# A change to a kernel

A Trainium2 kernel in Tile. Each change is traced through the code before it is run; then its result is given, and at the end why.

## The inputs

From the reference program:

~~~python
D_MODEL = 1024
BATCH = 1
SEQ = 256
DEPTH = 2
N_MIXERS = 2
HEAD_DIM = 64
MIX_WIDTH = D_MODEL
MEM_HEADS = 4
MEM_WIDTH = MEM_HEADS * HEAD_DIM
TOK_WIDTH = MIX_WIDTH - MEM_WIDTH
MEM_LEN = 256
S5_GROUP_CH = 16
S5_GROUPS = TOK_WIDTH // S5_GROUP_CH
S5_STATE = 64
DT_MIN = 0.001
DT_MAX = 0.1
MOBA_HEADS = TOK_WIDTH // HEAD_DIM
MOBA_BLOCK = 256
MOBA_TOPK = 3
Q_CHUNK = 32
FFN_HIDDEN = -(-(8 * D_MODEL) // (3 * 256)) * 256
N_S5_LAYERS = (DEPTH + 1) // 2
N_MOBA_LAYERS = DEPTH // 2
RMS_EPS = 1e-6
NEG_INF = -1e30
kernel_name = "hybrid_s5_moba_memory_trunk"
~~~

The reference program's inputs, by name, type and shape:

~~~text
x: float32 [1, 256, 1024]
mem: float32 [1, 256, 1024]
mem_norm_g: float32 [1024]
w_mem_kv: float32 [1024, 512]
mix_norm_g: float32 [2, 1024]
s5_w_in: float32 [1, 1024, 1024]
s5_lambda_re: float32 [1, 48, 64]
s5_lambda_im: float32 [1, 48, 64]
s5_log_dt: float32 [1, 48]
s5_b_re: float32 [1, 48, 64, 16]
s5_b_im: float32 [1, 48, 64, 16]
s5_c_re: float32 [1, 48, 16, 64]
s5_c_im: float32 [1, 48, 16, 64]
s5_d: float32 [1, 768]
s5_w_glu: float32 [1, 768, 768]
s5_b_glu: float32 [1, 768]
moba_w_in: float32 [1, 1024, 2560]
w_out: float32 [2, 1024, 1024]
ffn_norm_g: float32 [2, 1024]
w_gate: float32 [2, 1024, 2816]
w_up: float32 [2, 1024, 2816]
w_down: float32 [2, 2816, 1024]
final_norm_g: float32 [1024]
~~~

## The kernel

This version passes the check below.

~~~python
import math
from contextlib import ExitStack
import numpy as np
import concourse.bass as bass
import concourse.tile as tile
from concourse import mybir
F32 = mybir.dt.float32
F32R = mybir.dt.float32r
I32 = mybir.dt.int32
AF = mybir.ActivationFunctionType
ALU = mybir.AluOpType
AX = mybir.AxisListType
PSUM = bass.MemoryType.PSUM
P = 128
D = 1024
KT = D // P
T = 256
HID = 2816
FT = HID // P
NPAIR = 24
NG = 48
CH = 4
NCH = T // CH
HEADS = 12
MEMH = 4
EPS = 1e-6
BIG = 1e33
MAGIC = 12582912.0
SLOPES = [float(np.float32(2.0 ** (-8.0 * (n + 1) / HEADS))) for n in range(HEADS)]
C_ID = 0
C_MASK = 128
C_SGN = 130
C_E = 131
C_J = 163
C_N = 227
UNIT = 4
NU = NPAIR // UNIT
G_MEM, G_MIX0, G_MIX1, G_FFN0, G_FFN1, G_FIN = (8 * i for i in range(6))
P_BG = 48
P_D = 54
P_LR = 78
P_LI = 126
P_DT = 174
P_N = 222
def f32(ap):
    return ap.bitcast(F32)
class Trunk:
    def __init__(self, ctx, tc, I, O):
        self.ctx, self.tc, self.nc, self.I, self.O = ctx, tc, tc.nc, I, O
        self.chunks, self.loaded, self.queue = [], [], []
        self.n_load = 0
    def pool(self, ctx, name, bufs=1, **k):
        return ctx.enter_context(self.tc.tile_pool(name=name, bufs=bufs, reuse_waits="tile", **k))
    def rings(self, ctx, nm, raw, hi):
        self.raw, self.whi, self.wlo = (self.pool(ctx, nm + k, n) for k, n in
                                        (("raw", raw), ("hi", hi), ("lo", hi)))
        self.n_raw = raw
    def banks(self, ctx, nm, **banks):
        for k, n in banks.items():
            setattr(self, "ps_" + k, self.pool(ctx, nm + k, n, space=PSUM))
    def bank(self, kind):
        return getattr(self, "ps_" + kind).tile([P, 512], F32, tag=kind, name=kind)
    def plan(self, name, idx, shape, eng="av"):
        self.chunks.append((name, idx, shape, eng))
    def load_w(self, n=1):
        for _ in range(n):
            if self.n_load < self.stop:
                name, idx, (a, b), eng = self.chunks[self.n_load]
                self.n_load += 1
                raw = self.raw.tile([P, a * b], F32, tag="raw", name="raw")
                self.nc.sync.dma_start(out=raw, in_=self.I[name][idx])
                self.loaded.append((raw, b, eng))
    def split_w(self):
        nc = self.nc
        if not self.loaded:
            self.load_w()
        if not self.loaded:
            return
        raw, b, eng = self.loaded.pop(0)
        n = raw.shape[1]
        hi = self.whi.tile([P, n], F32R, tag="whi", name="whi")
        lo = self.wlo.tile([P, n], F32R, tag="wlo", name="wlo")
        if eng[0] == "a":
            nc.scalar.activation(out=hi, in_=raw, func=AF.Copy)
        else:
            nc.gpsimd.tensor_scalar(hi, raw, 1.0, 0.0, op0=ALU.mult, op1=ALU.add)
        e = nc.vector if eng[1] == "v" else nc.gpsimd
        e.tensor_sub(out=lo, in0=raw, in1=f32(hi))
        self.queue.append((hi.rearrange("p (a b) -> p a b", b=b), lo.rearrange("p (a b) -> p a b", b=b)))
        if len(self.loaded) < self.n_raw:
            self.load_w()
    def weights(self, ahead=2):
        while len(self.queue) < 1 + ahead and (self.loaded or self.n_load < self.stop):
            self.split_w()
        hi, lo = self.queue.pop(0)
        return [(hi[:, k], lo[:, k]) for k in range(hi.shape[1])]
    def mm3(self, out, lhs, rhs, first=True, last=True):
        n = len(lhs)
        mm = self.nc.tensor.matmul
        for i, ((ah, al), (bh, bl)) in enumerate(zip(lhs, rhs)):
            mm(out, ah, bh, start=(first and i == 0), stop=False)
            mm(out, ah, bl, start=False, stop=False)
            mm(out, al, bh, start=False, stop=(last and i == n - 1))
    def square(self, sums, x, k):
        nc = self.nc
        if k == 0:
            sums.append(self.tmp.tile([P, T], F32, tag="acc", name="acc"))
            nc.scalar.activation(out=sums[0], in_=x, func=AF.Square)
            return
        s = self.tmp.tile([P, T], F32, tag="sq", name="sq")
        nc.scalar.activation(out=s, in_=x, func=AF.Square)
        if k == KT - 1:
            sums.append(s)
        else:
            nc.gpsimd.tensor_add(out=sums[0], in0=sums[0], in1=s)
    def rstd_col(self, sums, nm):
        nc, v = self.nc, self.nc.vector
        ps = self.bank("pv")
        for h in range(2):
            for i, s in enumerate(sums):
                nc.tensor.matmul(ps[:, h:h + 1], s[:, h * P:(h + 1) * P], self.ones[:, 0:1],
                                 start=(i == 0), stop=(i == len(sums) - 1))
        x = self.small.tile([P, 2], F32, tag="rs_v", name="rs_v")
        y = self.small.tile([P, 2], F32, tag=nm, name=nm)
        w = self.small.tile([P, 2], F32, tag="rs_w", name="rs_w")
        v.tensor_scalar(x, ps[:, 0:2], 1.0 / D, EPS, op0=ALU.mult, op1=ALU.add)
        v.tensor_single_scalar(w.bitcast(I32), x.bitcast(I32), 1, op=ALU.arith_shift_right)
        v.tensor_scalar(y.bitcast(I32), w.bitcast(I32), -1, 1597463007, op0=ALU.mult, op1=ALU.add)
        for it in range(3):
            v.tensor_mul(w, y, y)
            v.scalar_tensor_tensor(w, x, -0.5, w, op0=ALU.mult, op1=ALU.mult)
            v.scalar_tensor_tensor(y, w, 1.5, y, op0=ALU.add, op1=ALU.mult)
        return y
    def rstd_row(self, rcol, nm, n=1, eighth=False):
        nc = self.nc
        d = self.tmp.tile([P, 2, P], F32, tag="diag", name="diag", bufs=1)
        for h in range(2):
            nc.vector.tensor_scalar_mul(d[:, h], self.ident, rcol[:, h:h + 1])
        ps = self.bank("pv")
        nc.tensor.matmul(ps[:, 0:T], self.ones, d.rearrange("p a b -> p (a b)"), start=True, stop=True)
        r = self.act.tile([P, n, T], F32, tag=nm, name=nm)
        for i in range(n):
            nc.scalar.activation(out=r[:, i], in_=ps[:, 0:T], func=AF.Copy)
        if eighth:
            r8 = self.act.tile([P, T], F32, tag=nm + "8", name=nm + "8")
            nc.scalar.activation(out=r8, in_=ps[:, 0:T], func=AF.Copy, scale=0.125)
            return r, r8
        return r
    def scaled(self, x, g, nm):
        nc = self.nc
        h = self.act.tile([P, T], F32R, tag=nm + "h", name=nm + "h")
        l = self.act.tile([P, T], F32R, tag=nm + "l", name=nm + "l")
        nc.scalar.activation(out=h, in_=x, func=AF.Copy, scale=g)
        nc.vector.scalar_tensor_tensor(l, x, g, f32(h), op0=ALU.mult, op1=ALU.subtract)
        return h, l
    def split(self, h, l, x):
        self.nc.scalar.activation(out=h, in_=x, func=AF.Copy)
        self.nc.vector.tensor_sub(out=l, in0=x, in1=f32(h))
    def gcol(self, off, k):
        return self.par[:, off + k:off + k + 1]
    def proj(self, xs, w, ps=None):
        ps = self.bank("mm")[:, :T] if ps is None else ps
        self.mm3(ps, w, xs)
        return ps
    def tok_part(self, ps, xs, part):
        w = self.weights()
        n = len(w)
        for h in range(2):
            t = slice(h * P, (h + 1) * P)
            self.mm3(ps[h], [(a[:, t], b[:, t]) for a, b in xs[part * n:part * n + n]], w, part == 0, part == 1)
    def v_evac(self, ps, rc, dst):
        nc = self.nc
        for h in range(2):
            o = ps[h].rearrange("p (a b) -> p a b", a=4)
            c = rc[:, h:h + 1]
            nc.scalar.activation(out=dst[:, h, :, 0], in_=o, func=AF.Copy, scale=c)
            nc.vector.scalar_tensor_tensor(dst[:, h, :, 1], o, c, f32(dst[:, h, :, 0]),
                                           op0=ALU.mult, op1=ALU.subtract)
    def qk_evac(self, pool, ps, r, nm, bufs, keep=False):
        if keep:
            t = pool.tile([P, T], F32, tag=nm + "f", name=nm + "f", bufs=bufs)
        else:
            t = self.tmp.tile([P, T], F32, tag="ev", name="ev")
        self.nc.vector.tensor_mul(t, ps, r)
        h = pool.tile([P, T], F32R, tag=nm + "h", name=nm + "h", bufs=bufs)
        l = pool.tile([P, T], F32R, tag=nm + "l", name=nm + "l", bufs=bufs)
        self.split(h, l, t)
        return h, l, t
    class Head:
        pass
    def mem_heads(self, out):
        hs = []
        for pr in range(2):
            for e in range(2):
                h = self.Head()
                h.slope, h.q, h.k, h.e = None, self.mq[pr], self.mk[pr], e
                h.vt, h.hd, h.out = self.mv, 2 * pr + e, out[pr]
                hs.append(h)
        return hs
    def moba_heads(self, p, q, k, vt, out):
        hs = []
        for e in range(2):
            h = self.Head()
            h.slope, h.q, h.k, h.e = SLOPES[2 * p + e], q, k, e
            h.vt, h.hd, h.out = vt, (2 * p + e) % 4, out
            hs.append(h)
        return hs
    def alibi(self, h):
        if h is not None and h.slope is not None:
            h.sb = self.ap.tile([P, 384], F32, tag="sb", name="sb", bufs=3)
            self.nc.gpsimd.tensor_scalar(h.sb, self.dist, -h.slope, 1.0, op0=ALU.mult, op1=ALU.mult)
    def lane(self, new, mid, old, kind="sc"):
        nc, v = self.nc, self.nc.vector
        mm = nc.tensor.matmul
        if new is not None:
            h = new
            r = slice(64 * h.e, 64 * h.e + 64)
            qh, ql, qf = h.q
            kh, kl, kf = h.k
            h.s = s = self.bank(kind)
            if h.slope is None:
                h.blocks = [(0, slice(0, T)), (1, slice(T, 2 * T))]
                h.order, h.n0 = [0, 2, 1, 3], 0
                for i, c in h.blocks:
                    t = slice(i * P, (i + 1) * P)
                    self.mm3(s[:, c], [(qh[r, t], ql[r, t])], [(kh[r], kl[r])])
            else:
                h.blocks = [(0, slice(0, P)), (1, slice(P, P + T))]
                h.order, h.n0 = [0, 1, 2], P
                mm(s[:, 0:P], qf[r, 0:P], kf[r, 0:P], start=True, stop=True)
                self.mm3(s[:, P:P + T], [(qh[r, P:T], ql[r, P:T])], [(kh[r], kl[r])])
        if mid is not None:
            h = mid
            n = len(h.order) * P
            tp = self.bank("tp")
            for i, c in enumerate(h.order):
                nc.tensor.transpose(tp[:, i * P:(i + 1) * P], h.p[:, c * P:(c + 1) * P], self.ident)
            h.ph = self.tmp.tile([P, 512], F32R, tag="ph", name="ph")
            h.pl = self.tmp.tile([P, 512], F32R, tag="pl", name="pl")
        if old is not None:
            h = old
            n = len(h.order) * P
            o = self.bank("pv")
            w = [h.vt[:, k, h.hd].rearrange("p a b -> p (a b)") for k in range(2)]
            mm(o[:, 0:T], w[0], h.ph[:, 0:T], start=True, stop=False)
            mm(o[:, 0:T], w[0], h.pl[:, 0:T], start=False, stop=False)
            mm(o[:, h.n0:T], w[1], h.ph[:, T:n], start=False, stop=False)
            mm(o[:, h.n0:T], w[1], h.pl[:, T:n], start=False, stop=True)
        if new is not None:
            h = new
            nm = self.small.tile([P, 2], F32, tag="nm", name="nm")
            if h.slope is None:
                src = h.s
                v.tensor_reduce(nm, src.rearrange("p (a b) -> p a b", a=2), axis=AX.X, op=ALU.max, negate=True)
            else:
                src = h.sb
                mx = self.small.tile([P, 2], F32, tag="mx", name="mx")
                for i, c in h.blocks:
                    v.tensor_tensor_reduce(out=src[:, c], in0=src[:, c], in1=h.s[:, c], scale=1.0, scalar=-3e38,
                                           op0=ALU.add, op1=ALU.max, accum_out=mx[:, i:i + 1])
                v.tensor_scalar_mul(nm, mx, -1.0)
            sm = self.small.tile([P, 2], F32, tag="sm", name="sm")
            h.p = self.tmp.tile([P, 512], F32, tag="p", name="p")
            for i, c in h.blocks:
                nc.scalar.activation(out=h.p[:, c], in_=src[:, c], func=AF.Exp, bias=nm[:, i:i + 1],
                                     accum_out=sm[:, i:i + 1])
        if mid is not None:
            h = mid
            n = len(h.order) * P
            nc.scalar.activation(out=h.ph[:, :n], in_=tp[:, :n], func=AF.Copy)
            v.tensor_sub(out=h.pl[:, :n], in0=tp[:, :n], in1=f32(h.ph[:, :n]))
        if new is not None:
            h = new
            ri = self.small.tile([P, 2], F32, tag="ri", name="ri")
            v.reciprocal(ri, sm)
            for i, c in h.blocks:
                v.tensor_scalar_mul(h.p[:, c], h.p[:, c], ri[:, i:i + 1])
        if old is not None:
            h = old
            r = slice(64 * h.e, 64 * h.e + 64)
            if h.e == 0:
                self.ot = self.tmp.tile([P, T], F32, tag="otile", name="otile")
            t = self.tmp.tile([P, T], F32, tag="ot", name="ot")
            nc.scalar.activation(out=t[r], in_=o[64:128, 0:T], func=AF.Copy)
            v.tensor_add(out=self.ot[r], in0=o[0:64, 0:T], in1=t[r])
            if h.e == 1:
                self.split(*h.out, self.ot)
    def st(self, *shape, keep=False):
        i = self._n = getattr(self, "_n", -1) + 1
        if shape == (5, NG) and not keep:
            self._w = getattr(self, "_w", -1) + 1
            return self.yp.tile([P, 5, NG], F32, name=f"st{i}", tag=f"y{self._w}")
        if not shape and not keep:
            k = self._s = getattr(self, "_s", -1) + 1
            if k < 10:
                if k % 5 == 0:
                    self._t = self.yp.tile([P, 5, NG], F32, name=f"st{i}", tag=f"y{4 + k // 5}")
                return self._t[:, k % 5]
        return self.s5s.tile([P, *(shape or (NG,))], F32, name=f"st{i}", tag=f"st{i}")
    def exp_front(self, x):
        nc, v = self.nc, self.nc.vector
        t, k, r, th = (self.st() for _ in range(4))
        v.tensor_scalar(t, x, 1.4426950408889634, MAGIC, op0=ALU.mult, op1=ALU.add)
        v.tensor_scalar(k, t, MAGIC, -127.0, op0=ALU.subtract, op1=ALU.max)
        v.tensor_scalar_min(k, k, 128.0)
        v.scalar_tensor_tensor(r, k, -0.693145751953125, x, op0=ALU.mult, op1=ALU.add)
        v.scalar_tensor_tensor(r, k, -1.42860682030941723e-06, r, op0=ALU.mult, op1=ALU.add)
        nc.scalar.activation(out=th, in_=r, func=AF.Tanh, scale=0.5)
        v.tensor_scalar(t.bitcast(I32), k, 127.0, 8388608.0, op0=ALU.add, op1=ALU.mult)
        return t, th
    def exp_back(self, t, th):
        v = self.nc.vector
        n, d = self.st(), self.st()
        v.tensor_scalar_add(n, th, 1.0)
        v.tensor_scalar(d, th, -1.0, 1.0, op0=ALU.mult, op1=ALU.add)
        v.reciprocal(d, d)
        v.tensor_mul(n, n, d)
        v.tensor_mul(n, n, t)
        return n
    def s5_coef(self):
        nc, v = self.nc, self.nc.vector
        par, con = self.par, self.con
        lr, li, ldt = par[:, P_LR:P_LR + NG], par[:, P_LI:P_LI + NG], par[:, P_DT:P_DT + NG]
        sgn = con[:, C_SGN:C_SGN + 1]
        self.halfpi, self.nsgn, self.sc2pi = (self.st(1, keep=True) for _ in range(3))
        PR, PI = self.st(5, NG, keep=True), self.st(5, NG, keep=True)
        self.PR, self.PI = PR, PI
        self.WR, self.WI = self.st(CH, NG, keep=True), self.st(CH, NG, keep=True)
        self.m4, self.f4 = self.st(keep=True), self.st(keep=True)
        e1 = self.exp_front(ldt)
        AR, AI = self.st(5, NG), self.st(5, NG)
        w1, w2 = self.st(5, NG), self.st(5, NG)
        v.memset(AR[:, 4], 1.0)
        v.memset(AI[:, 4], 0.0)
        v.memset(self.halfpi, math.pi / 2)
        v.tensor_scalar_mul(self.nsgn, sgn, -1.0)
        v.tensor_scalar_mul(self.sc2pi, sgn, -6.283185)
        yield
        dt = self.exp_back(*e1)
        x, th = self.st(), self.st()
        v.tensor_mul(x, lr, dt)
        v.tensor_mul(th, li, dt)
        e2 = self.exp_front(x)
        t, r, ab, sn, cs = (self.st() for _ in range(5))
        v.tensor_scalar(t, th, 1.0 / (2 * math.pi), MAGIC, op0=ALU.mult, op1=ALU.add)
        v.tensor_scalar_sub(t, t, MAGIC)
        v.scalar_tensor_tensor(r, t, -6.28125, th, op0=ALU.mult, op1=ALU.add)
        v.scalar_tensor_tensor(r, t, -1.9350051879882812e-03, r, op0=ALU.mult, op1=ALU.add)
        v.scalar_tensor_tensor(r, t, -3.01991598196757e-07, r, op0=ALU.mult, op1=ALU.add)
        v.tensor_scalar(r, r, 3.1415925, -3.1415925, op0=ALU.min, op1=ALU.max)
        nc.scalar.activation(out=ab, in_=r, func=AF.Abs)
        nc.scalar.activation(out=sn, in_=r, func=AF.Sin)
        nc.scalar.activation(out=cs, in_=ab, func=AF.Sin, scale=-1.0, bias=self.halfpi)
        v.tensor_scalar_mul(self.f4, r, 2.0 / math.pi)
        yield
        mag = self.exp_back(*e2)
        den, nr, fr, fi, u1, u2 = (self.st() for _ in range(6))
        v.tensor_mul(u1, mag, mag)
        v.tensor_mul(self.m4, u1, u1)
        v.tensor_mul(u1, lr, lr)
        v.tensor_mul(u2, li, li)
        v.tensor_add(den, u1, u2)
        v.reciprocal(den, den)
        v.tensor_mul(AR[:, 3], mag, cs)
        v.tensor_mul(AI[:, 3], mag, sn)
        yield
        def cmul(o, a, b):
            n = o.stop - o.start
            bc = lambda z: z[:, a:a + 1].to_broadcast([P, n, NG])
            p, q = w1[:, 0:n], w2[:, 0:n]
            v.tensor_mul(p, AR[:, b], bc(AR))
            v.tensor_mul(q, AI[:, b], bc(AI))
            v.tensor_sub(AR[:, o], p, q)
            v.tensor_mul(p, AR[:, b], bc(AI))
            v.tensor_mul(q, AI[:, b], bc(AR))
            v.tensor_add(AI[:, o], p, q)
        cmul(slice(2, 3), 3, slice(3, 4))
        cmul(slice(0, 2), 2, slice(2, 4))
        yield
        v.tensor_scalar_add(nr, AR[:, 3], -1.0)
        v.tensor_mul(u1, nr, lr)
        v.tensor_mul(u2, AI[:, 3], li)
        v.tensor_add(u1, u1, u2)
        v.tensor_mul(fr, u1, den)
        v.tensor_mul(u1, AI[:, 3], lr)
        v.tensor_mul(u2, nr, li)
        v.tensor_sub(u1, u1, u2)
        v.tensor_mul(fi, u1, den)
        yield
        bc = lambda a: a[:, None, :].to_broadcast([P, 5, NG])
        v.tensor_mul(w1, AR, bc(fr))
        v.tensor_mul(w2, AI, bc(fi))
        v.tensor_sub(PR, w1, w2)
        v.tensor_mul(w1, AR, bc(fi))
        v.tensor_mul(w2, AI, bc(fr))
        v.tensor_add(w1, w1, w2)
        v.tensor_scalar_mul(PI, w1, sgn)
        yield
        for i in range(CH):
            v.tensor_scalar_mul(self.WR[:, i], AR[:, CH - i], self.nsgn)
            v.tensor_copy(out=self.WI[:, i], in_=AI[:, CH - i])
        yield
    def s5_buffers(self):
        nc = self.nc
        t = lambda nm, n: [self.s5t.tile([P, 512], F32, name=f"{nm}{i}", tag=f"{nm}{i}") for i in range(n)]
        self.tm, self.dec, self.vin = t("tm", 3), t("dec", 2), t("vin", 2)
        gj = lambda a: a.rearrange("p (a b) -> p a b", b=NCH)
        for a in self.tm:
            nc.gpsimd.memset(a, 0.0)
        for a in self.dec + self.vin:
            nc.gpsimd.memset(gj(a)[:, :, 0:1], 0.0)
        self.dm = self.s5s.tile([32, NPAIR, 32], F32, name="dm", tag="dm")
        nc.gpsimd.tensor_mul(self.dm, self.con[0:32, C_E:C_E + 32][:, None, :].to_broadcast([32, NPAIR, 32]),
                             self.par[0:32, P_D:P_D + NPAIR][:, :, None].to_broadcast([32, NPAIR, 32]))
    def s5_load(self, b):
        u = self.unit[b] = self.Head()
        G = slice(2 * UNIT * b, 2 * UNIT * (b + 1))
        u.G = G
        u.b, u.c = [], []
        for i in range(2):
            for nm, l in (("b", u.b), ("c", u.c)):
                t = self.s5t.tile([P, 2 * UNIT, 16], F32, tag=f"{nm}{i}", name=f"{nm}{i}", bufs=2)
                self.nc.sync.dma_start(out=t, in_=self.I[nm][i][:, G])
                l.append(t)
    def new(self, tag, bufs, n=512):
        return self.s5t.tile([P, n], F32, tag=tag, name=tag, bufs=bufs)
    def s5_ab(self, b):
        v, g = self.nc.vector, self.nc.gpsimd
        u, U = self.unit[b], UNIT
        n = U * 5 * 32
        u.AB, m1, m2 = self.new("AB", 2, n), self.new("tA", 1, n), self.new("tB", 1, n)
        at = lambda a, gg: a.rearrange("p (q i g c) -> p q i g c", q=U, i=5, g=2)[:, :, :, gg]
        for gg in range(2):
            co = lambda a: (a[:, :, u.G].rearrange("p i (q g) -> p q i g", g=2)[:, :, :, gg]
                            [:, :, :, None].to_broadcast([P, U, 5, 16]))
            be = lambda a: (a.rearrange("p (q g) c -> p q g c", g=2)[:, :, gg][:, :, None, :]
                            .to_broadcast([P, U, 5, 16]))
            g.tensor_mul(at(m1, gg), be(u.b[0]), co(self.PR))
            v.tensor_mul(at(m2, gg), be(u.b[1]), co(self.PI))
        v.tensor_add(u.AB, m1, m2)
    def s5_wo(self, b):
        v, g, con = self.nc.vector, self.nc.gpsimd, self.con
        u, U = self.unit[b], UNIT
        u.wo, m1, m2 = self.new("wo", 4), self.new("tA", 1), self.new("tB", 1)
        gic = lambda a: a.rearrange("p (a i c) -> p a i c", i=CH, c=16)
        cw = lambda a: a[:, :, u.G].rearrange("p i a -> p a i")[:, :, :, None].to_broadcast([P, 2 * U, CH, 16])
        ce = lambda a: a[:, :, None, :].to_broadcast([P, 2 * U, CH, 16])
        g.tensor_mul(gic(m1), ce(u.c[0]), cw(self.WR))
        v.tensor_mul(gic(m2), ce(u.c[1]), cw(self.WI))
        v.tensor_sub(u.wo, m1, m2)
        u.rc, u.rs = self.new("rc", 4), self.new("rs", 4)
        g.tensor_mul(u.rc.rearrange("p (a b) -> p a b", b=NCH),
                     self.f4[:, u.G][:, :, None].to_broadcast([P, 2 * U, NCH]),
                     con[:, C_J:C_J + NCH][:, None, :].to_broadcast([P, 2 * U, NCH]))
        v.tensor_scalar(u.rs, u.rc, MAGIC, MAGIC, op0=ALU.add, op1=ALU.subtract)
        g.tensor_sub(u.rc, u.rc, u.rs)
    def s5_wp(self, b):
        nc = self.nc
        u, U = self.unit[b], UNIT
        ps = self.bank("tp")
        for q in range(U):
            nc.tensor.transpose(ps[:, q * P:(q + 1) * P], u.AB[:, q * 160:q * 160 + P], self.ident)
        u.wp, u.ws = self.new("wp", 2), self.new("ws", 2)
        nc.scalar.activation(out=u.wp, in_=ps, func=AF.Copy)
        hs = lambda a: a.rearrange("p (q h s) -> p q h s", q=U, h=2)
        for h in range(2):
            nc.scalar.activation(out=hs(u.ws)[:, :, h], in_=hs(ps)[:, :, 1 - h], func=AF.Copy)
    def s5_rot(self, b):
        nc = self.nc
        u = self.unit[b]
        nc.scalar.activation(out=u.rs, in_=u.rc, func=AF.Sin, scale=self.sc2pi)
        nc.scalar.activation(out=u.rc, in_=u.rc, func=AF.Abs)
        nc.scalar.activation(out=u.rc, in_=u.rc, func=AF.Sin, scale=-6.283185, bias=self.halfpi)
        u.dec = self.dec[b % 2]
        nc.scalar.activation(out=u.dec.rearrange("p (a b) -> p a b", b=NCH)[:, :, 1:],
                             in_=self.m4[:, u.G][:, :, None].to_broadcast([P, 2 * UNIT, NCH - 1]), func=AF.Copy)
    def s5_tm(self, b):
        nc, v = self.nc, self.nc.vector
        u, U = self.unit[b], UNIT
        u.wx = self.new("wx", 3)
        for h in range(2):
            nc.sync.dma_start(out=u.wx[64 * h:64 * h + 64], in_=u.wo[64 - 64 * h:128 - 64 * h])
        gic = lambda a: a.rearrange("p (a i c) -> p a i c", i=CH, c=16)
        ps = self.bank("tp")
        for q in range(U):
            nc.tensor.matmul(ps[0:32, q * P:(q + 1) * P], u.AB[:, q * 160 + P:q * 160 + 160],
                             u.wo[:, q * P:(q + 1) * P], start=True, stop=True)
        k0 = gic(ps)[0:32, :, 0]
        v.tensor_add(out=k0, in0=k0, in1=self.dm[:, U * b:U * b + U].rearrange("p q (g c) -> p (q g) c", g=2))
        u.tm = self.tm[b % 3]
        for i in range(CH):
            nc.scalar.activation(out=gic(u.tm)[32 * i:32 * i + 32, :, i:CH], in_=gic(ps)[0:32, :, 0:CH - i],
                                 func=AF.Copy)
    def u_evac(self, c, ps, rc):
        nc, v, con = self.nc, self.nc.vector, self.con
        u64 = self.s5t.tile([64, 8, CH, 32], F32, name="u64", tag="u64")
        for i in range(CH):
            h, o = i // 2, 64 * (i % 2)
            src = ps[h][o:o + 64].rearrange("p (a b) -> p a b", b=32)
            nc.scalar.activation(out=u64[:, :, i], in_=src, func=AF.Copy, scale=rc[o:o + 64, h:h + 1])
        ps = self.bank("tp")
        for q in range(8):
            nc.tensor.transpose(ps[:, q * 64:(q + 1) * 64], u64[:, q].rearrange("p a b -> p (a b)"),
                                self.ident[0:64, 0:64])
        src = ps.rearrange("p (a b) -> p a b", b=64)
        for n in range(2):
            t = self.act.tile([P, UNIT, 2, NCH], F32, name=f"u2_{2 * c + n}", tag=f"gl{2 * c + n}")
            self.u2.append([t[:, q].rearrange("p a b -> p (a b)") for q in range(UNIT)])
            for gg in range(2):
                m = con[:, C_MASK + gg:C_MASK + gg + 1]
                s, dst = src[:, 4 * n:4 * n + 4], t[:, :, gg]
                if gg:
                    nc.scalar.activation(out=dst, in_=s, func=AF.Copy, scale=m)
                else:
                    v.tensor_scalar_mul(dst, s, m)
    def s5_state_mm(self, b):
        u = self.unit[b]
        u.ps = []
        for w in (u.wp, u.ws):
            ps = self.bank("sc")
            for q in range(UNIT):
                self.nc.tensor.matmul(ps[:, q * P:(q + 1) * P], w[:, q * P:(q + 1) * P], self.u2[b][q],
                                      start=True, stop=True)
            u.ps.append(ps)
    def s5_scan(self, b):
        v = self.nc.vector
        u = self.unit[b]
        gj = lambda a: a.rearrange("p (a b) -> p a b", b=NCH)
        m1, m2 = self.vin[b % 2], self.new("B", 1)
        for m, ps, rot in zip((m1, m2), u.ps, (u.rc, u.rs)):
            v.tensor_mul(gj(m)[:, :, 1:], gj(ps)[:, :, :-1], gj(rot)[:, :, 1:])
        v.tensor_add(out=gj(m1)[:, :, 1:], in0=gj(m1)[:, :, 1:], in1=gj(m2)[:, :, 1:])
        u.z = self.new("Z", 2)
        v.tensor_tensor_scan(u.z, u.dec, m1, 0.0, op0=ALU.mult, op1=ALU.add)
    def s5_turn(self, b):
        u = self.unit[b]
        self.nc.gpsimd.tensor_mul(u.rs, u.z, u.rs)
        self.nc.vector.tensor_mul(u.rc, u.z, u.rc)
    def s5_y(self, b):
        nc = self.nc
        u = self.unit[b]
        py = self.bank("sc")
        for q in range(UNIT):
            c = slice(q * P, (q + 1) * P)
            nc.tensor.matmul(py[:, c], self.u2[b][q], u.tm[:, c], start=True, stop=False)
            nc.tensor.matmul(py[:, c], u.rc[:, c], u.wo[:, c], start=False, stop=False)
            nc.tensor.matmul(py[:, c], u.rs[:, c], u.wx[:, c], start=False, stop=True)
        hf = b % 2
        if hf == 0:
            self.yv = self.s5t.tile([P, CH, 8, 16], F32, name="yv", tag="u64")
        src = py.rearrange("p (q g i c) -> p g i q c", q=UNIT, g=2, i=CH)
        for gg in range(2):
            r = slice(64 * gg, 64 * gg + 64)
            dst = self.yv[r, :, UNIT * hf:UNIT * hf + UNIT]
            if gg:
                nc.scalar.activation(out=dst, in_=src[r, gg], func=AF.Copy)
            else:
                nc.vector.tensor_copy(out=dst, in_=src[r, gg])
    def s5_gelu(self, o):
        nc = self.nc
        tp = self.bank("tp")
        for i in range(CH):
            nc.tensor.transpose(tp[:, i * P:(i + 1) * P], self.yv[:, i].rearrange("p a b -> p (a b)"),
                                self.ident)
        src = tp.rearrange("p (i g j) -> p g i j", i=CH, g=2)
        for gg in range(2):
            f = 2 * o + gg
            y = self.yp.tile([P, T], F32, tag=f"y{f}", name=f"y{f}")
            nc.scalar.activation(out=y.rearrange("p (i j) -> p i j", i=CH), in_=src[:, gg], func=AF.Gelu)
            h = self.act.tile([P, T], F32R, tag=f"xg{f}h", name=f"yh{f}")
            l = self.act.tile([P, T], F32R, tag=f"xg{f}l", name=f"yl{f}")
            self.split(h, l, y)
            self.y.append(y)
            self.yhl.append((h, l))
    def glu(self, out):
        nc, v = self.nc, self.nc.vector
        hb = self.small.tile([P, 6], F32, name="hb", tag="hb", bufs=1)
        v.tensor_scalar_mul(hb, self.par[:, P_BG:P_BG + 6], 0.5)
        for f in range(6):
            ps = self.proj(self.yhl, self.weights())
            t = self.tmp.tile([P, T], F32, tag="ev", name="ev")
            nc.scalar.activation(out=t, in_=ps, func=AF.Tanh, scale=0.5, bias=hb[:, f:f + 1])
            w = self.tmp.tile([P, T], F32, tag="ev2", name="ev2")
            v.scalar_tensor_tensor(w, t, 1.0, self.y[f], op0=ALU.add, op1=ALU.mult)
            h, l = out[f]
            nc.scalar.activation(out=h, in_=w, func=AF.Copy, scale=0.5)
            v.scalar_tensor_tensor(l, w, 0.5, f32(h), op0=ALU.mult, op1=ALU.subtract)
    def mixers0(self, memcat):
        nc, v, I = self.nc, self.nc.vector, self.I
        nc.sync.dma_start(out=self.par, in_=I["par"])
        xt = [self.act.tile([P, 2, T], F32, tag=f"gl{i}", name=f"x{i}") for i in range(4)]
        load_x = lambda i: nc.sync.dma_start(out=xt[i], in_=I["x"][:, 2 * i:2 * i + 2])
        load_x(0)
        load_x(1)
        self.load_w()
        nc.sync.dma_start(out=self.con, in_=I["con"])
        load_x(2)
        load_x(3)
        self.load_w(2)
        self.unit = {}
        self.s5_load(0)
        v.memset(self.ones, 1.0)
        x = [xt[k // 2][:, k % 2] for k in range(KT)]
        sums, xs = [], []
        coef = self.s5_coef()
        next(coef)
        for k in range(4):
            xs.append(self.scaled(x[k], self.gcol(G_MIX0, k), f"xg{k}"))
        self.split_w()
        next(coef)
        for k in range(4):
            self.square(sums, x[k], k)
        for k in range(4, KT):
            xs.append(self.scaled(x[k], self.gcol(G_MIX0, k), f"xg{k}"))
        self.split_w()
        for k in range(4, KT):
            self.square(sums, x[k], k)
        next(coef)
        self.s5_buffers()
        self.u2, self.y, self.yhl = [], [], []
        ups = [[self.bank("mm")[:, :T] for _ in range(2)], [self.bank("sc")[:, :T] for _ in range(2)], None]
        self.tok_part(ups[0], xs, 0)
        rc = self.rstd_col(sums, "rc")
        next(coef)
        self.tok_part(ups[0], xs, 1)
        next(coef)
        next(coef)
        self.s5_load(1)
        self.s5_ab(0)
        self.u_evac(0, ups[0], rc)
        next(coef)
        self.tok_part(ups[1], xs, 0)
        r, r8 = self.rstd_row(rc, "rr", 1, True)
        self.s5_wo(0)
        self.tok_part(ups[1], xs, 1)
        self.s5_wp(0)
        self.s5_rot(0)
        ups[2] = [self.bank("mm")[:, :T] for _ in range(2)]
        self.tok_part(ups[2], xs, 0)
        self.s5_load(2)
        self.s5_ab(1)
        self.u_evac(1, ups[1], rc)
        self.s5_tm(0)
        self.tok_part(ups[2], xs, 1)
        self.s5_wo(1)
        self.u_evac(2, ups[2], rc)
        fill = self.fillers0(xs, r8, memcat)
        for s in range(2, NU + 4):
            self.step(s, fill)
        for _ in fill:
            pass
    def step(self, s, fill):
        t1, t2, m1, m2 = s, s - 1, s - 2, s - 3
        ok = lambda b: 0 <= b < NU
        if ok(t1 + 1) and t1 + 1 not in self.unit:
            self.s5_load(t1 + 1)
        if ok(m1):
            self.s5_state_mm(m1)
        if ok(t2):
            self.s5_wp(t2)
        if ok(m2):
            self.s5_turn(m2)
        if ok(t1):
            self.s5_ab(t1)
        if ok(m1):
            self.s5_scan(m1)
        next(fill, None)
        if ok(t2):
            self.s5_rot(t2)
        if ok(m2):
            self.s5_y(m2)
        if ok(t1):
            self.s5_wo(t1)
        if ok(t2):
            self.s5_tm(t2)
        next(fill, None)
        if ok(m2) and m2 % 2:
            self.s5_gelu(m2 // 2)
    def fillers0(self, xs, r8, memcat):
        nc = self.nc
        self.mq = []
        for m in range(2):
            ps = self.proj(xs, self.weights())
            yield
            self.mq.append(self.qk_evac(self.act, ps, r8, "mq", 2))
        ms, sums = [], []
        for i in range(4):
            t = self.tmp.tile([P, 2, T], F32, tag="xin", name="xin")
            nc.sync.dma_start(out=t, in_=self.I["mem"][:, 2 * i:2 * i + 2])
            for j in range(2):
                k = 2 * i + j
                ms.append(self.scaled(t[:, j], self.gcol(G_MEM, k), f"xg{k}"))
                self.square(sums, t[:, j], k)
            if i == 1:
                yield
        rc = self.rstd_col(sums, "rc_mem")
        rr = self.rstd_row(rc, "rr_mem")
        self.mk = []
        for m in range(2):
            ps = self.proj(ms, self.weights())
            yield
            self.mk.append(self.qk_evac(self.act, ps, rr[:, 0], f"mk{m}", 1))
        self.mv = self.act.tile([P, 2, MEMH, 2, 64], F32R, name="mv", tag="mv")
        ps = [self.bank("mm")[:, :T] for _ in range(2)]
        self.tok_part(ps, ms, 0)
        yield
        self.tok_part(ps, ms, 1)
        yield
        self.v_evac(ps, rc, self.mv)
        hs = self.mem_heads(memcat)
        at = lambda i: hs[i] if 0 <= i < len(hs) else None
        for i in range(len(hs) + 2):
            self.lane(at(i), at(i - 1), at(i - 2), "mm")
            yield
    def mixers1(self, pool, xs, rc, r, r8, cat):
        self.ap = pool
        heads, done = [], [0]
        at = lambda i: heads[i] if 0 <= i < len(heads) else None
        def lane(final=False):
            i = done[0]
            if i >= len(heads) + (2 if final else 0):
                return False
            done[0] += 1
            self.alibi(at(i + 1))
            self.lane(at(i), at(i - 1), at(i - 2))
            return True
        self.mq = []
        for m in range(2):
            ps = self.proj(xs, self.weights())
            self.mq.append(self.qk_evac(self.act, ps, r8, "mq", 2))
        heads += self.mem_heads(cat[6:8])
        for grp in range(3):
            vt = pool.tile([P, 2, 4, 2, 64], F32R, tag="vt", name="vt", bufs=2)
            ps = [self.bank("mm")[:, :T] for _ in range(2)]
            for i in range(2):
                self.tok_part(ps, xs, i)
                lane()
            self.v_evac(ps, rc, vt)
            for p in (2 * grp, 2 * grp + 1):
                ps = self.proj(xs, self.weights())
                q = self.qk_evac(pool, ps, r8, "qq", 3, keep=True)
                lane()
                ps = self.proj(xs, self.weights())
                k = self.qk_evac(pool, ps, r[:, 0], "kk", 3, keep=True)
                hs = self.moba_heads(p, q, k, vt, cat[p])
                if done[0] >= len(heads):
                    self.alibi(hs[0])
                heads += hs
                lane()
        return lambda: lane(True)
    def residual(self, ps, k, g, sums, xn=None):
        nc = self.nc
        x = self.x[k]
        if xn is not None:
            a, b = (z.rearrange("p (i j) -> p i j", i=CH) for z in (ps, x))
            nc.vector.tensor_add(out=xn.rearrange("p (j i) -> p i j", i=CH), in0=a, in1=b)
            x = self.x[k] = xn
        else:
            nc.vector.tensor_add(out=x, in0=ps, in1=x)
        h = self.scaled(x, self.gcol(g, k), f"xg{k}") if g is not None else None
        self.square(sums, x, k)
        return h
    def w_out(self, cat, order, g, lane=None):
        sums, xs = [], []
        late = 2
        a, b = order[:-late], order[-late:]
        first = []
        for k in range(3):
            w = self.weights(3 - k)
            ps = self.bank("mm")[:, :T]
            self.mm3(ps, [w[i] for i in a], [cat[i] for i in a], True, False)
            first.append((ps, w))
            if lane is not None:
                lane()
        while lane is not None and lane():
            pass
        for k in range(KT):
            if k < 3:
                ps, w = first[k]
                self.mm3(ps, [w[i] for i in b], [cat[i] for i in b], False, True)
            else:
                w = self.weights()
                ps = self.proj([cat[i] for i in order], [w[i] for i in order])
            xs.append(self.residual(ps, k, g, sums))
        return xs, sums
    def ffn(self, pool, xs, sums, g, xn=None):
        nc, v = self.nc, self.nc.vector
        hid = []
        rr = None
        def finish(f, s, t):
            w = self.tmp.tile([P, T], F32, tag="ev2", name="ev2")
            v.tensor_mul(w, s, t[:, T:2 * T])
            h = pool.tile([P, T], F32R, tag=f"hh{f}", name=f"hh{f}")
            l = pool.tile([P, T], F32R, tag=f"hl{f}", name=f"hl{f}")
            self.split(h, l, w)
            hid.append((h, l))
        late = None
        for f in range(FT):
            ps = self.bank("mm")
            for j in range(2):
                self.mm3(ps[:, j * T:(j + 1) * T], self.weights(), xs)
                if j == 0 and late is not None:
                    finish(*late)
            if rr is None:
                rr = self.rstd_row(self.rstd_col(sums, "rc"), "rr", 2)
            t = self.tmp.tile([P, 512], F32, tag="p", name="gu")
            v.tensor_mul(t, ps, rr.rearrange("p a b -> p (a b)"))
            s = self.tmp.tile([P, T], F32, tag="ev", name="ev")
            nc.scalar.activation(out=s, in_=t[:, 0:T], func=AF.Silu)
            late = (f, s, t)
        sums = []
        out = []
        for m in range(KT):
            ps = self.bank("mm")[:, :T]
            n = 0
            for c in range(3):
                w = self.weights()
                if late is not None:
                    finish(*late)
                    late = None
                self.mm3(ps, w, hid[n:n + len(w)], c == 0, c == 2)
                n += len(w)
            out.append(self.residual(ps, m, g, sums, xn[m] if xn else None))
        return out, sums
    def hl(self, nm, n):
        a = [self.act.tile([P, 2, T], F32R, tag=f"{nm}{i}", name=f"{nm}{i}") for i in range(n)]
        return [(t[:, 0], t[:, 1]) for t in a]
    def run(self):
        nc, tc, ctx = self.nc, self.tc, self.ctx
        full, halfk = (KT, P), (KT // 2, T)
        for i in range(6):
            self.plan("w_u", i, halfk)
        for i in range(2):
            self.plan("w_q0", i, full)
        for i in range(2):
            self.plan("w_mk", i, full)
        for i in range(2):
            self.plan("w_mv", i, halfk)
        for i in range(6):
            self.plan("w_glu", i, (6, P))
        self.stop = len(self.chunks)
        def layer(i):
            for c in range(KT):
                self.plan(f"w_out{i}", c, full)
            for c in range(2 * FT):
                self.plan(f"w_gu{i}", c, full)
            for c in range(KT):
                for j, n in enumerate((8, 7, 7)):
                    self.plan(f"w_down{i}_{j}", c, (n, P))
        layer(0)
        for c in range(2):
            self.plan("w_q1", c, full)
        for c in range(18):
            self.plan("w_qkv1", c, full if c // 2 % 3 else halfk, "ag" if c % 4 == 1 else "av")
        layer(1)
        self.cst, self.act, self.tmp, self.small = (
            self.pool(ctx, n, b) for n, b in (("cst", 1), ("act", 1), ("tmp", 2), ("small", 2)))
        self.par = self.cst.tile([P, P_N], F32, name="par")
        self.con = self.cst.tile([P, C_N], F32, name="con")
        self.ones = self.cst.tile([P, P], F32, name="ones")
        self.ident = self.con[:, C_ID:C_ID + P]
        memcat = self.hl("mcat", 2)
        ctx.enter_context(tc.manual_schedule())
        with ExitStack() as sx:
            self.banks(sx, "a", mm=2, sc=3, tp=2, pv=1)
            with ExitStack() as sy:
                self.s5s = self.pool(sy, "s5s")
                self.s5t = self.pool(sy, "s5t")
                self.yp = self.pool(sy, "yp")
                self.rings(sy, "a", 3, 3)
                self.mixers0(memcat)
                gl = self.hl("gl", 6)
                self.glu(gl)
        self.stop = len(self.chunks)
        with ExitStack() as sx:
            self.banks(sx, "b", mm=3, sc=2, tp=2, pv=1)
            self.rings(sx, "b", 5, 5)
            xp = self.pool(sx, "xp")
            new = lambda nm: [xp.tile([P, T], F32, tag=f"{nm}{k}", name=f"{nm}{k}") for k in range(KT)]
            self.load_w(3)
            self.x = new("xa")
            for k in range(KT):
                nc.sync.dma_start(out=self.x[k], in_=self.I["x"][:, k])
            self.load_w(2)
            xs, sums = self.w_out(gl + memcat, [6, 7, 0, 1, 2, 3, 4, 5], G_FFN0)
            with ExitStack() as sy:
                xs, sums = self.ffn(self.pool(sy, "hid0"), xs, sums, G_MIX1, new("xb"))
            rc = self.rstd_col(sums, "rc")
            r, r8 = self.rstd_row(rc, "rr", 1, True)
            with ExitStack() as sy:
                ap = self.pool(sy, "att")
                self.dist = ap.tile([P, 384], F32, name="dist", tag="dist")
                nc.sync.dma_start(out=self.dist, in_=self.I["dist"])
                cat = self.hl("gl", 6) + self.hl("mcat", 2)
                lane = self.mixers1(ap, xs, rc, r, r8, cat)
                xs, sums = self.w_out(cat, [6, 7, 0, 1, 2, 3, 4, 5], G_FFN1, lane)
            with ExitStack() as sy:
                _, sums = self.ffn(self.pool(sy, "hid1"), xs, sums, None)
            rr = self.rstd_row(self.rstd_col(sums, "rc"), "rr")
            for k in range(KT):
                t = self.tmp.tile([P, T], F32, tag="ev", name="ev")
                nc.vector.scalar_tensor_tensor(t, self.x[k], self.gcol(G_FIN, k), rr[:, 0],
                                               op0=ALU.mult, op1=ALU.mult)
                nc.sync.dma_start(out=self.O["out"][:, k], in_=t)
def trunk(tc, I, O):
    with ExitStack() as ctx:
        Trunk(ctx, tc, I, O).run()
def _consts():
    c = np.zeros((P, C_N), np.float32)
    c[:, C_ID:C_ID + P] = np.eye(P)
    p = np.arange(P)
    for g in range(2):
        c[:, C_MASK + g] = (p // 16) % 2 == g
    c[:, C_SGN] = np.where(p < 64, -1.0, 1.0)
    c[:, C_E:C_E + 32] = (p[:, None] % 16) == (np.arange(32)[None] % 16)
    c[:, C_J:C_J + NCH] = np.arange(NCH)[None]
    q = p[:, None]
    k = np.arange(T)[None]
    d0 = np.where(k[:, :P] <= q, q - k[:, :P], BIG)
    d1 = np.where(k <= q + P, q + P - k, BIG)
    return c, np.concatenate([d0, d1], 1).astype(np.float32)
def _feat_perm():
    o, g, r, c = np.meshgrid(np.arange(3), np.arange(2), np.arange(8), np.arange(16), indexing="ij")
    return (((o * 8 + r) * 2 + g) * 16 + c).reshape(-1)
def _mt(w, per=2):
    K, M = w.shape
    a = w.reshape(K // P, P, M // P // per, per, P).transpose(2, 1, 3, 0, 4)
    return np.ascontiguousarray(a).reshape(M // P // per, P, per * K)
def _mv(w, parts=1):
    K, M = w.shape
    a = w.reshape(parts, K // P // parts, P, M // T, T).transpose(3, 0, 2, 1, 4)
    return np.ascontiguousarray(a).reshape(M // T * parts, P, K // P // parts * T)
def _cols(v):
    return np.ascontiguousarray(v.reshape(-1, P).T)
def layout(inp):
    a = {k: np.asarray(v) for k, v in inp.items()}
    perm = _feat_perm()
    tok = a["x"].shape[1]
    xT = a["x"][0].T.reshape(KT, P, NCH, CH).transpose(1, 0, 3, 2).reshape(P, KT, tok)
    memT = a["mem"][0].T.reshape(KT, P, T).transpose(1, 0, 2)
    con, dist = _consts()
    r = {"con": con, "dist": dist, "x": xT, "mem": memT}
    dup = lambda z: np.concatenate([z, z], 0)
    lr, li = dup(a["s5_lambda_re"][0].T), dup(a["s5_lambda_im"][0].T)
    ldt = np.broadcast_to(a["s5_log_dt"][0][None], (P, NG))
    d = a["s5_d"][0].reshape(NPAIR, 32).T
    r["par"] = np.concatenate(
        [_cols(a["mem_norm_g"]), _cols(a["mix_norm_g"][0]), _cols(a["mix_norm_g"][1]),
         _cols(a["ffn_norm_g"][0]), _cols(a["ffn_norm_g"][1]), _cols(a["final_norm_g"]),
         _cols(a["s5_b_glu"][0][perm]), np.concatenate([d] * 4, 0), lr, li, ldt], 1)
    br, bi = (a[n][0].transpose(1, 0, 2) for n in ("s5_b_re", "s5_b_im"))
    cr, ci = (a[n][0].transpose(2, 0, 1) for n in ("s5_c_re", "s5_c_im"))
    r["b"] = np.stack([np.concatenate([br, bi], 0), np.concatenate([bi, br], 0)])
    r["c"] = np.stack([np.concatenate([cr, ci], 0), np.concatenate([ci, cr], 0)])
    w = a["s5_w_in"][0]
    r["w_u"] = _mv(w[:, :768], 2)
    r["w_q0"] = _mt(w[:, 768:], 1)
    kv = a["w_mem_kv"]
    r["w_mk"] = _mt(kv[:, :256], 1)
    r["w_mv"] = _mv(kv[:, 256:], 2)
    r["w_glu"] = _mt(a["s5_w_glu"][0][perm][:, perm], 1)
    r["w_out0"] = _mt(np.concatenate([a["w_out"][0][:768][perm], a["w_out"][0][768:]], 0), 1)
    r["w_out1"] = _mt(a["w_out"][1], 1)
    w = a["moba_w_in"][0]
    r["w_q1"] = _mt(w[:, 2304:], 1)
    qkv = []
    for g in range(3):
        qkv += list(_mv(w[:, 1536 + g * 256:1536 + (g + 1) * 256], 2))
        for p in (2 * g, 2 * g + 1):
            qkv += [_mt(w[:, o + p * P:o + (p + 1) * P], 1)[0] for o in (0, 768)]
    r["w_qkv1"] = np.stack(qkv)
    for i in range(2):
        gu = np.stack([a["w_gate"][i].reshape(D, FT, P), a["w_up"][i].reshape(D, FT, P)], 2).reshape(D, 2 * HID)
        r[f"w_gu{i}"] = _mt(gu, 1)
        wd = _mt(a["w_down"][i], 1).reshape(KT, P, FT, P)
        for j, (lo, hi) in enumerate(((0, 8), (8, 15), (15, 22))):
            r[f"w_down{i}_{j}"] = wd[:, :, lo:hi].reshape(KT, P, (hi - lo) * P)
    return {k: np.ascontiguousarray(v) for k, v in r.items()}
def kernel(**inputs):
    import concourse.bacc as _bacc
    from concourse.bass_utils import run_bass_kernel_spmd as _run
    nc = _bacc.Bacc("TRN2", target_bir_lowering=False, num_devices=1)
    arrays = layout(inputs)
    I = {n: nc.dram_tensor(f"in_{n}", z.shape, mybir.dt.from_np(z.dtype), kind="ExternalInput").ap()
         for n, z in arrays.items()}
    O = {"out": nc.dram_tensor("out_0", (P, KT, T), F32, kind="ExternalOutput").ap()}
    with tile.TileContext(nc) as tc:
        trunk(tc, I, O)
    r = _run(nc, [{f"in_{n}": z for n, z in arrays.items()}], core_ids=[0])
    out = r.results[0]["out_0"]
    return np.ascontiguousarray(out.transpose(2, 1, 0)).reshape(1, T, D)
~~~

## The check

Each version is built for the chip and then run in the instruction-level simulator with its race detector on. The run must end, and the outputs must be finite and agree with the reference within bounds. A version can fail by a data race, a semaphore race, a deadlock, NaN or inf, wrong values, a read of memory that it has not written, or a refusal by the build. The simulator fills memory that was never written with NaN and refuses most reads of bytes that still belong to an earlier tile. Tile gives a tile its slot at its first write; tiles of one tag take their slots in the order in which the code first writes them, while other ready work may be reordered; a deadlock over slots is found when the kernel is built.

## Change 1, to the kernel above

~~~diff
--- before.py
+++ after.py
@@ -47,13 +47,14 @@
 class Trunk:
     def __init__(self, ctx, tc, I, O):
         self.ctx, self.tc, self.nc, self.I, self.O = ctx, tc, tc.nc, I, O
-        self.chunks, self.loaded, self.queue = [], [], []
+        self.chunks, self.loaded, self.half, self.queue = [], [], [], []
         self.n_load = 0
     def pool(self, ctx, name, bufs=1, **k):
         return ctx.enter_context(self.tc.tile_pool(name=name, bufs=bufs, reuse_waits="tile", **k))
-    def rings(self, ctx, nm, raw, hi):
+    def rings(self, ctx, nm, raw, hi, lo, ahead):
+        self.ahead = ahead
         self.raw, self.whi, self.wlo = (self.pool(ctx, nm + k, n) for k, n in
-                                        (("raw", raw), ("hi", hi), ("lo", hi)))
+                                        (("raw", raw), ("hi", hi), ("lo", lo)))
         self.n_raw = raw
     def banks(self, ctx, nm, **banks):
         for k, n in banks.items():
@@ -70,28 +71,38 @@
                 raw = self.raw.tile([P, a * b], F32, tag="raw", name="raw")
                 self.nc.sync.dma_start(out=raw, in_=self.I[name][idx])
                 self.loaded.append((raw, b, eng))
-    def split_w(self):
+    def split_hi(self):
         nc = self.nc
         if not self.loaded:
             self.load_w()
         if not self.loaded:
             return
         raw, b, eng = self.loaded.pop(0)
-        n = raw.shape[1]
-        hi = self.whi.tile([P, n], F32R, tag="whi", name="whi")
-        lo = self.wlo.tile([P, n], F32R, tag="wlo", name="wlo")
+        hi = self.whi.tile([P, raw.shape[1]], F32R, tag="whi", name="whi")
         if eng[0] == "a":
             nc.scalar.activation(out=hi, in_=raw, func=AF.Copy)
         else:
             nc.gpsimd.tensor_scalar(hi, raw, 1.0, 0.0, op0=ALU.mult, op1=ALU.add)
-        e = nc.vector if eng[1] == "v" else nc.gpsimd
+        self.half.append((raw, hi, b, eng))
+    def split_lo(self):
+        if not self.half:
+            self.split_hi()
+        if not self.half:
+            return
+        raw, hi, b, eng = self.half.pop(0)
+        lo = self.wlo.tile([P, raw.shape[1]], F32R, tag="wlo", name="wlo")
+        e = self.nc.vector if eng[1] == "v" else self.nc.gpsimd
         e.tensor_sub(out=lo, in0=raw, in1=f32(hi))
         self.queue.append((hi.rearrange("p (a b) -> p a b", b=b), lo.rearrange("p (a b) -> p a b", b=b)))
-        if len(self.loaded) < self.n_raw:
+        if len(self.loaded) + len(self.half) < self.n_raw:
             self.load_w()
-    def weights(self, ahead=2):
-        while len(self.queue) < 1 + ahead and (self.loaded or self.n_load < self.stop):
-            self.split_w()
+    def weights(self, ahead=None):
+        ahead = self.ahead if ahead is None else ahead
+        more = lambda: self.loaded or self.n_load < self.stop
+        while len(self.queue) < 1 + ahead and (self.half or more()):
+            self.split_lo()
+        while len(self.queue) + len(self.half) < 2 + ahead and more():
+            self.split_hi()
         hi, lo = self.queue.pop(0)
         return [(hi[:, k], lo[:, k]) for k in range(hi.shape[1])]
     def mm3(self, out, lhs, rhs, first=True, last=True):
@@ -606,13 +617,13 @@
         next(coef)
         for k in range(4):
             xs.append(self.scaled(x[k], self.gcol(G_MIX0, k), f"xg{k}"))
-        self.split_w()
+        self.split_lo()
         next(coef)
         for k in range(4):
             self.square(sums, x[k], k)
         for k in range(4, KT):
             xs.append(self.scaled(x[k], self.gcol(G_MIX0, k), f"xg{k}"))
-        self.split_w()
+        self.split_lo()
         for k in range(4, KT):
             self.square(sums, x[k], k)
         next(coef)
@@ -766,7 +777,7 @@
         a, b = order[:-late], order[-late:]
         first = []
         for k in range(3):
-            w = self.weights(3 - k)
+            w = self.weights(2 - k)
             ps = self.bank("mm")[:, :T]
             self.mm3(ps, [w[i] for i in a], [cat[i] for i in a], True, False)
             first.append((ps, w))
@@ -867,14 +878,14 @@
                 self.s5s = self.pool(sy, "s5s")
                 self.s5t = self.pool(sy, "s5t")
                 self.yp = self.pool(sy, "yp")
-                self.rings(sy, "a", 3, 3)
+                self.rings(sy, "a", 3, 3, 2, 1)
                 self.mixers0(memcat)
                 gl = self.hl("gl", 6)
                 self.glu(gl)
         self.stop = len(self.chunks)
         with ExitStack() as sx:
             self.banks(sx, "b", mm=3, sc=2, tp=2, pv=1)
-            self.rings(sx, "b", 5, 5)
+            self.rings(sx, "b", 5, 5, 4, 2)
             xp = self.pool(sx, "xp")
             new = lambda nm: [xp.tile([P, T], F32, tag=f"{nm}{k}", name=f"{nm}{k}") for k in range(KT)]
             self.load_w(3)
~~~

### Trace

1. The hunks, in order.
 - `__init__` adds an empty list `self.half`.
 - `rings` takes `lo` and `ahead`, stores `self.ahead`, and sizes the lo pool separately.
 - `split_w` becomes `split_hi` (pops `loaded`, writes a `whi` tile, appends to `half`) and `split_lo` (pops `half`, writes a `wlo` tile, appends to `queue`, perhaps loads another `raw`).
 - `weights` takes its depth from `self.ahead`, fills `queue` to 1 + ahead, then `queue` + `half` to 2 + ahead.
 - `mixers0` has two `split_w` calls turned into `split_lo`.
 - `w_out` calls `weights(2 - k)` instead of `weights(3 - k)`.
 - `run` has rings "a" as raw 3, hi 3, lo 2, ahead 1, and rings "b" as raw 5, hi 5, lo 4, ahead 2.
 No PSUM bank, tile shape or DRAM index changes.

2. Names. `self.half` sits beside `self.halfpi` and the local `halfk`, which are different names. `self.ahead` is set in `rings`, which runs before `mixers0` and before the phase-b `w_out`, so each `weights()` finds it. Every `split_w` call visible in the code is renamed. In `rings` the three sizes pair with `raw`, `whi`, `wlo` in the right order. Closed by `(("raw", raw), ("hi", hi), ("lo", lo))`.

3. Phase a, first trips. `load_w()` and then `load_w(2)` give loaded = 3, which fills the three raw slots.
 The first `split_lo` finds `half` empty and calls `split_hi`: loaded 2, half 1, hi tile 0. It then pops: half 0, lo tile 0, queue 1. Since 2 + 0 < 3, chunk 3 is loaded and loaded is 3.
 The second `split_lo` does the same: hi tile 1, lo tile 1, queue 2, loaded 3. Both lo slots are taken, as are two of the three hi slots.
 Is the raw slot free for chunk 3? Raw 0 was read by the Copy and by `e.tensor_sub(out=lo, in0=raw, ...)`, both emitted before the load. It frees without needing anything later.

4. The first `tok_part` calls `weights()` with ahead = 1. Queue is 2, so no `split_lo`. 2 + 0 < 3, so one `split_hi` writes hi tile 2 into the third slot; half 1, loaded 2. Pop leaves queue 1. The matmuls of w0 are emitted at once for both h.
 Second `weights()`: queue 1 < 2, so `split_lo` writes lo tile 2. Only two lo slots exist. Does lo 2 wait on a reader emitted later? It needs the slot of lo 0, whose matmuls are already in the PE stream ahead of this point. Queue 2, half 0, loaded 2 < 3, so one load. Then `split_hi` writes hi tile 3 into the slot of hi 0, also already consumed. No cycle.

5. General count, phase a. At a `wlo` allocation the unconsumed lo tiles are those in `queue`, at most 1 before it and 2 after it, with two slots. At a `whi` allocation the unconsumed ones are `queue` + `half`, at most 3 after it, with three slots. This holds only if no caller keeps a popped weight across another `weights()`. `tok_part` uses `w` before returning. `proj(xs, self.weights())` and `glu` emit `mm3` before any further call. The yields in `fillers0` come after `proj` or `tok_part` returns, so no weight is held over a yield. Closed.

6. Middle and end of phase a. Steady state after a pop is queue 1, half 1, loaded 2, and each trip pops half, loads one and takes one hi.
 Planned chunks: 6 + 2 + 2 + 2 + 6 = 18. Calls: six `tok_part` for u, two for q, two for mk, two `tok_part` for mv, six in `glu`, which is 18.
 At chunk 17, `more()` is false but `self.half` or `queue` still holds the remaining weights. On the last call queue has one entry, so `pop(0)` succeeds. Does any entry leak into ring b and keep a tile of a closed pool? All 18 are popped, so `loaded`, `half` and `queue` are empty. Closed by the loop test `(self.half or more())`, which drains `half` even when nothing is left to load.

7. Raw lifetime. A raw tile now lives through `half`. Live raws are loaded + half. A load in `split_lo` happens only under `len(self.loaded) + len(self.half) < self.n_raw`, leaving at most n_raw. The load inside `split_hi` happens only with `loaded` empty, when `half` is also empty or 1. In phase b, `load_w(3)` and `load_w(2)` make 5 with n_raw = 5 and nothing before them. The DMA that reuses a slot must wait for both the ACT Copy and the subtraction. Both are accessors of that tile emitted earlier, and Tile tracks them from the access history.

8. Phase b, first `w_out`. k = 0: `weights(2)` runs three `split_lo` (queue 3, loaded 5) and one `split_hi` (half 1, loaded 4). Hi in use 4 of 5, lo 3 of 4. Pop w0.
 k = 1: `weights(1)`: queue is 2, not < 2; 2 + 1 = 3, not < 3. Nothing allocated; pop w1.
 k = 2: `weights(0)`: queue 1, not < 1; 1 + 1 = 2, not < 2. Pop w2; queue 0, half 1.
 The three weights are held in `first`, along with three mm banks of ring b's three. Hi 4 live and lo 3 live while held. No allocation waits on the late matmuls.
 k = 3: `weights()` comes after the second `mm3` of w0, w1 and w2. It needs three lo tiles with one slot never used. The other two come from w0 and w1, whose last readers are already emitted. Hi grows from one half tile to four; again only consumed slots are reused.

9. Second `w_out`, entered from `mixers1` with queue 2, half 1. `weights(2)` runs `split_lo` (queue 3, half 0), then `split_hi` (half 1): hi 4, lo 3. The later steps match step 8. The interleaved `lane()` calls touch neither `whi` nor `wlo`, so holding weights across them blocks nothing.

10. `ffn`. The gate/up loop passes `self.weights()` straight into `mm3`. In the down loop `finish(*late)` sits between the pop and `mm3` but allocates no weight tile. Before the pop hi count is 4 and lo count 3, so both fit. At the end of the plan, `more()` goes false and `half` then `queue` drain as in step 6.

11. Order of weights and engines. Chunks pass through three FIFOs (`loaded`, `half`, `queue`), so the nth call still gets chunk n. `eng` travels with the tuple; for "ag" chunks the subtraction stays on GpSimd with SBUF operands only. `lo` reads `raw` and the matching `hi`, written by the Copy emitted before it, possibly one call earlier. That is a cross-engine read Tile orders with a semaphore. Operands are the same as before, so values are identical, and the matmul flags are untouched.

12. Space. The wlo pools shrink by one slot of 4 KiB per partition in each phase, and nothing grows.

13. Weighing. No fault is met. The riskiest new access is the write of a `wlo` tile into a two-slot ring in phase a; it closes because `self.mm3(ps[h], ...)` and `self.mm3(ps, w, xs)` consume each popped weight before the next `weights()`. The held weights of `w_out` close by `self.weights(2 - k)`, which keeps lo at 3 of 4 and hi at 4 of 5. The forecast is a pass.

Verdict before the run: it passes the check (chance of passing: 95 in 100).

### Result

The version passed the check.

## Why change 1 passed

A near version deadlocked:

~~~text
DeadlockException: Deadlock detected!
Tile whi_5916 (needed by I-5917, InstActivation from kernel.py::83) is waiting for a slot of tag 'whi' (without tag= or offset=, a tile's tag is its name) of pool 'bhi' (bufs=5); all of that tag's slots are held by whi_5588, whi_5664, whi_5737, whi_5813, whi_5874.
Tile wlo_5912 (needed by I-5913, InstTensorTensor from kernel.py::95) is waiting for a slot of tag 'wlo' (without tag= or offset=, a tile's tag is its name) of pool 'blo' (bufs=4); all of that tag's slots are held by wlo_5660, wlo_5733, wlo_5809, wlo_5870.
[cut]
~~~

From that version to this one:

~~~diff
--- before.py
+++ after.py
@@ -778,5 +778,5 @@
         first = []
         for k in range(3):
-            w = self.weights(2)
+            w = self.weights(2 - k)
             ps = self.bank("mm")[:, :T]
             self.mm3(ps, [w[i] for i in a], [cat[i] for i in a], True, False)
~~~

The easiest place to break is the first loop of `w_out`. It keeps three popped weights in `first`, and their last matmuls come only in the second loop. Ring b has `rings(sx, "b", 5, 5, 4, 2)`: 5 hi slots and 4 lo slots.

With `w = self.weights(2 - k)`, trip 0 brings lo to 3 and hi to 4, counting the tile in `half`. Trips 1 and 2 ask for queue 2 then 1, and queue + half 3 then 2. Both are already met, so nothing is allocated while w0, w1 and w2 are held. At k = 3 their late `mm3` calls have been emitted.

The near version has `w = self.weights(2)` there. Trip 1 takes lo 4 and hi 5. Trip 2 finds queue 2, so `split_lo` wants a fifth lo tile and `split_hi` a sixth hi tile, while w0 and w1 wait for matmuls written later.

The message shows this: `wlo_5912` waits with four lo tiles held, and `whi_5916` waits with five hi tiles held. The deciding rule, that a tile waits for a slot until a holder is released, comes from the message; the counts come from the code. It does not name the `w_out` call, and both give these counts, but the tile numbers fit the second. `whi_5588` lies far before `wlo_5660`, as in the steady state left by `mixers1`, while the first call would write its first hi and lo tiles one right after the other. A likely reason, inferred from the code, is that in the second call the late matmuls need `cat[5]`. The last `lane()` writes it on ScalarE and VectorE after the blocked trip-2 splits. In the first call the late matmuls need only `gl` tiles written before the loop, so they can run and free the slots.

On a chip. No chip run of this version is shown, and a pass in the simulator leaves that open.

The trace in hindsight. Step 8 decided it: it counted lo 3 of 4 and hi 4 of 5 while `first` holds three weights, and found no allocation at k = 1 or k = 2. The recount agrees, and step 9 gives the same totals for the second call. Steps 3 to 5 recount correctly for ring a with three hi and two lo slots, as do the 18 calls of step 6 and the 4 KiB slot of step 12. The pass settles the doubts over slot waits in both rings and over the drain of `half`. The near version's deadlock confirms that the depth in that loop was the tight place.

To carry over. When a ring is shortened or a prefetch is split into two stages, count the live tiles of each tag in any loop that keeps popped tiles across further calls. Compare the peak with each ring's own slot count, including tiles still in the intermediate list.
